# A change to a kernel

A Trainium2 kernel in raw Bass. Each change is traced through the code before it is run; then its result is given, and at the end why.

## The inputs

From the reference program:

~~~python
D_MODEL = 1024
BATCH = 1
SEQ = 512
DEPTH = 2
A_WIDTH = D_MODEL // 2
A_GROUPS = 4
A_GROUP_DIM = A_WIDTH // A_GROUPS
A_CHUNK = 128
HEAD_DIM = 64
B_HEADS = (D_MODEL // 2) // HEAD_DIM
B_KV_HEADS = 2
B_HPG = B_HEADS // B_KV_HEADS
B_WIDTH = B_HEADS * HEAD_DIM
KV_WIDTH = B_KV_HEADS * HEAD_DIM
N_BRANCH = 3
L_CMP = 32
STRIDE_CMP = 16
L_SEL = 64
N_SEL = 16
WINDOW = 256
QBLK = 128
SPLIT_SIZES = (A_WIDTH, A_WIDTH, B_WIDTH, KV_WIDTH, KV_WIDTH, KV_WIDTH, KV_WIDTH, KV_WIDTH, KV_WIDTH, B_HEADS * N_BRANCH)
IN_WIDTH = sum(SPLIT_SIZES)
POOL_WINDOWS = (2, 4, 8, 16)
POOL_GROUPS = 4
POOL_GROUP_DIM = D_MODEL // POOL_GROUPS
N_EXPERT_GROUPS = 4
EXPERTS_PER_GROUP = 8
D_EXPERT = 256
TOP_K_EXPERTS = 2
N_EVEN = (DEPTH + 1) // 2
N_ODD = DEPTH // 2
EPS = 1e-6
NEG_INF = -1e30
FORCE_SCORE = 1e4
kernel_name = 'hybrid_gmlp_nsa_pool_hmoe'
_drawn_inputs = setup_inputs
def setup_inputs(seed: int = 0) -> dict:
    key = jax.random.key(seed)
    keys = iter(jax.random.split(key, 32))
    def nrm(shape, scale):
        return jax.random.normal(next(keys), shape, jnp.float32) * scale
    def gain(shape, noise=0.05):
        return 1.0 + noise * jax.random.normal(next(keys), shape, jnp.float32)
    E, O, L = N_EVEN, N_ODD, DEPTH
    NG, EPG, F = N_EXPERT_GROUPS, EXPERTS_PER_GROUP, D_EXPERT
    return {
        'x': nrm((BATCH, SEQ, D_MODEL), 1.0),
        'mix_norm_even': gain((E, D_MODEL)),
        'w_in': nrm((E, D_MODEL, IN_WIDTH), D_MODEL ** -0.5),
        'a_v_gain': gain((E, A_GROUPS, A_GROUP_DIM)),
        'a_w_s': nrm((E, A_GROUPS, A_CHUNK, A_CHUNK), 0.5 * A_CHUNK ** -0.5),
        'a_b_s': gain((E, A_GROUPS, A_CHUNK), 0.1),
        'q_gain': gain((E, HEAD_DIM)),
        'k_gain': gain((E, N_BRANCH, HEAD_DIM)),
        'cmp_pe': nrm((E, L_CMP, HEAD_DIM), 0.5),
        'w_cmp_k': nrm((E, L_CMP, HEAD_DIM, HEAD_DIM), (L_CMP * HEAD_DIM) ** -0.5),
        'w_cmp_v': nrm((E, L_CMP, HEAD_DIM, HEAD_DIM), (L_CMP * HEAD_DIM) ** -0.5),
        'w_out': nrm((E, D_MODEL, D_MODEL), D_MODEL ** -0.5),
        'mix_norm_odd': gain((O, D_MODEL)),
        'w_pool': nrm((O, POOL_GROUPS, POOL_GROUP_DIM, POOL_GROUP_DIM), POOL_GROUP_DIM ** -0.5),
        'b_pool': nrm((O, POOL_GROUPS, POOL_GROUP_DIM), 0.01),
        'pool_scale': gain((O, D_MODEL), 0.1),
        'ffn_norm': gain((L, D_MODEL)),
        'w_router_group': nrm((L, D_MODEL, NG), D_MODEL ** -0.5),
        'b_router_group': nrm((L, NG), 0.01),
        'w_router_expert': nrm((L, D_MODEL, NG, EPG), D_MODEL ** -0.5),
        'b_router_expert': nrm((L, NG, EPG), 0.01),
        'w_exp_gate': nrm((L, NG, EPG, D_MODEL, F), D_MODEL ** -0.5),
        'w_exp_up': nrm((L, NG, EPG, D_MODEL, F), D_MODEL ** -0.5),
        'w_exp_down': nrm((L, NG, EPG, F, D_MODEL), F ** -0.5),
    }
def setup_inputs(seed=0):
    import zlib
    import numpy as np
    out = dict(_drawn_inputs(seed))
    spreads = {}
    factors = {'a_v_gain': 3.126,
     'k_gain': 3.462,
     'b_pool': 4.148,
     'b_router_group': 3.554,
     'b_router_expert': 2.988}
    for name, (base, spread) in spreads.items():
        noise = np.random.default_rng([zlib.crc32(name.encode()), seed]).standard_normal(out[name].shape)
        drawn = base * np.exp(spread * noise) if base else spread * noise
        out[name] = __import__('jax').numpy.asarray(drawn.astype(out[name].dtype))
    for name, factor in factors.items():
        out[name] = (out[name] * factor).astype(out[name].dtype)
    return out
~~~

## The kernel

This version passes the check below. Parts that the changes do not touch are left out, as marked.

~~~python
import concourse.bass as bass
from concourse import mybir
from contextlib import ExitStack
F32 = mybir.dt.float32
BF16 = mybir.dt.bfloat16
I32 = mybir.dt.int32
ALU = mybir.AluOpType
ACT = mybir.ActivationFunctionType
AX = mybir.AxisListType.X
P = 128
D = 1024
SEQ = 512
NB = SEQ // P
KD = D // P
# ... lines 15 to 17 left out
NH = 8
# ... lines 19 to 28 left out
def build(nc, t):
    ctx = ExitStack()
    with ctx:
        def sb(name, cols, dt=F32, parts=P):
            return ctx.enter_context(nc.sbuf_tensor(name, [parts, cols], dt))
        def sem(name):
            return ctx.enter_context(nc.semaphore(name))
# ... lines 36 to 38 left out
        NORM = sb("norm", 2 * NB * D)
# ... lines 40 to 43 left out
        ident = sb("ident", P)
# ... lines 45 to 64 left out
        gains = sb("gains", 4 * KD)
        r_bias = sb("r_bias", LAYERS * 36)
        w_r = sb("w_r", KD * 36)
# ... lines 68 to 79 left out
        vstd = mix[:, 512:528]
        vrstd = mix[:, 528:544]
# ... lines 82 to 96 left out
        def bank(i):
            return ps[i // 2][:, i % 2, :]
# ... lines 99 to 102 left out
        xT = NORM[:, 4096:8192].rearrange("p (k t) -> p k t", k=KD)
        pooled = NORM[:, 4096:8192].rearrange("p (b k t) -> p b k t", b=NB, k=KD)
# ... lines 105 to 108 left out
        ws_raw = W1[:, 11264:11776].rearrange("p (g s) -> p g s", g=4)
        wsT = W1[:, 11776:12288].rearrange("p (g t) -> p g t", g=4)
        wout = W1[:, 0:8192].rearrange("p (k n) -> p k n", k=KD)
# ... lines 112 to 125 left out
        v_gain = W1[:, 11776:12288]
# ... lines 127 to 129 left out
        sc = NORM[:, 2048:3072].rearrange("p (b h n) -> p b h n", b=NB, h=NH)
        scT = NORM[:, 3072:4096].rearrange("p (g t) -> p g t", g=2)
        pcT = R[:, 5120:6144].rearrange("p (j t) -> p j t", j=8)
        xg = [TMP[:, s * 1024:(s + 1) * 1024] for s in range(2)]
        xgT = TMP[:, 2048:3072].rearrange("p (k t) -> p k t", k=KD)
# ... lines 135 to 137 left out
        rx = [x.rearrange("p (k t) -> p k t", k=KD) for x in xg]
# ... lines 139 to 150 left out
        wg_rows = t["w_exp_gate"].rearrange("l g e (p k) f -> (l g e) p (k f)", k=KD)
        wu_rows = t["w_exp_up"].rearrange("l g e (p k) f -> (l g e) p (k f)", k=KD)
        wd_rows = t["w_exp_down"].rearrange("l g e (p j) d -> (l g e) p (j d)", j=2)
        CH = [("q", 1024, 512), ("kc_vc_ks_vs", 1536, 512), ("kw_vw_gates", 2048, 280),
# ... lines 155 to 161 left out
        s_x = sems("x_loaded", NB)
        s_w = sems("win_loaded", len(CH))
        s_gain = sem("first_gain_loaded")
        s_small = sem("small_loaded")
        s_wr = sem("router_loaded")
        s_wcmp = sem("wcmp_loaded")
        s_ws = sem("ws_loaded")
        s_wout = sem("wout_loaded")
        s_poolw = sem("pool_weights_loaded")
        s_pool0 = sem("pool_consts")
        s_const = sem("consts")
        s_sq = sem("norm_squares")
        s_ms = sem("norm_mean")
        s_sd = sem("norm_std")
        s_rs = sem("norm_rstd")
# ... lines 177 to 181 left out
        s_pe_ = sem("proj_evac")
# ... lines 183 to 187 left out
        s_vn = sem("v_normed")
        s_vg = sem("v_gained")
        s_mt = sem("mix_transposed")
        s_mta = sem("mix_evac_act")
        s_mtv = sem("mix_evac_dve")
# ... lines 193 to 203 left out
        s_c1 = sem("cmp_shifted")
# ... lines 205 to 207 left out
        s_c5 = sem("cmp_prob_evac")
        s_csr = sem("cmp_scoresT_read")
# ... lines 210 to 217 left out
        s_ob = sem("values_read")
        s_yt = sem("mixed_transposed")
        s_yv = sem("mixedT_dve")
# ... lines 221 to 285 left out
        SMALL = 16 * 14
# ... lines 287 to 290 left out
        def out_bank(b, half):
            return bank(7) if b < NB - 1 else bank(2 + half)
# ... lines 293 to 300 left out
        def half(l, i, h):
# ... lines 302 to 324 left out
        def load_router(eng, l):
            wr = w_r[:, :].rearrange("p (k c) -> p k c", k=KD)
            eng.dma_start(wr[:, :, 0:4], t["w_router_group"][l].rearrange("(p k) g -> p k g", k=KD))\
               .then_inc(s_wr, 16)
            eng.dma_start(wr[:, :, 4:36], t["w_router_expert"][l].rearrange("(p k) g e -> p k (g e)", k=KD))\
# ... lines 330 to 332 left out
        def _(sp):
            gn = [t["mix_norm_even"][0], t["ffn_norm"][0], t["mix_norm_odd"][0], t["ffn_norm"][1]]
            def load_gain(n):
# ... lines 336 to 338 left out
                return sp.dma_start(gain_v[:, n, :], gn[n].rearrange("(p k) -> p k", k=KD))
# ... lines 340 to 342 left out
            def load_win(ch):
                _, c0, n = CH[ch]
                dst = win[ch % 2][:, 0:KD * n].rearrange("p (k n) -> p k n", k=KD)
                src = t["w_in"][0].rearrange("(p k) n -> p k n", k=KD)[:, :, c0:c0 + n]
# ... lines 347 to 375 left out
            for n in (1, 2, 3):
                load_gain(n).then_inc(s_small, 16)
            rb = r_bias[:, :].rearrange("p (l c) -> p l c", l=LAYERS)
            sp.dma_start(rb[:, :, 0:4], t["b_router_group"].unsqueeze(0).to_broadcast([P, LAYERS, 4])).then_inc(s_small, 16)
            sp.dma_start(rb[:, :, 4:36], t["b_router_expert"].rearrange("l g e -> l (g e)").unsqueeze(0)
                          .to_broadcast([P, LAYERS, 32])).then_inc(s_small, 16)
            sp.dma_start(v_gain, t["a_v_gain"].rearrange("o g d -> o (g d)").to_broadcast([P, 512])).then_inc(s_small, 16)
            sp.dma_start(kc_gain[:, :], t["k_gain"][0, 0:1, :].to_broadcast([P, HD])).then_inc(s_small, 16)
            with nc.allow_non_contiguous_dma(reason="a few columns of small vectors"):
                for h in range(2):
                    r = slice(HD * h, HD * h + HD)
                    sp.dma_start(q_gain[r, :], t["q_gain"].rearrange("o d -> d o")).then_inc(s_small, 16)
                    sp.dma_start(k_gain[r, :], t["k_gain"][0, 1:3, :].rearrange("r d -> d r")).then_inc(s_small, 16)
                sp.dma_start(b_s[:, :], t["a_b_s"][0].rearrange("g t -> t g")).then_inc(s_small, 16)
                for h in range(2):
                    sp.dma_start(pe[HD * h:HD * h + HD, :], t["cmp_pe"][0].rearrange("l d -> d l")).then_inc(s_small, 16)
            load_router(sp, 0)
            sp.dma_start(ws_raw, t["a_w_s"][0].rearrange("g t s -> t g s")).then_inc(s_ws, 16)
# ... lines 394 to 406 left out
                            sp.dma_start(wcmp[64 * g:64 * g + 64, w], t[name][0].rearrange("l d e -> d l e"))\
                              .then_inc(s_wcmp, 16)
            sp.wait_ge(s_pj, 16)
            for g in range(2):
                rows = t["w_out"][0, 512 + 256 * g:768 + 256 * g, :]
                sp.dma_start(wout[HD * g:HD * g + HD, 4:8, :], rows.rearrange("(i d) n -> d i n", d=HD))\
                  .then_inc(s_wout, 16)
            sp.wait_ge(s_pj, 20)
            sp.dma_start(wout[:, 0:4, :], t["w_out"][0, 0:512, :].rearrange("(k p) n -> p k n", p=P)).then_inc(s_wout, 16)
            for l in range(LAYERS):
                n = 1 + 2 * l
                if l == 0:
                    sp.wait_ge(s_ob, NB)
                    sp.dma_start(w_pool.rearrange("p (g i) e -> p g i e", g=4),
# ... lines 421 to 440 left out
                for i in range(3, MAIN):
                    for h in range(2):
                        sp.wait_ge(s_gud, half(l, i - 3, h if i in HALVED else 1))
# ... lines 444 to 480 left out
                if l == 0:
# ... lines 482 to 484 left out
                    sp.wait_ge(s_gud, half(0, MAIN - 1, 1))
# ... lines 486 to 496 left out
        def _(pool):
            g = nc.gpsimd
            count = [0]
            def link(ins):
                count[0] += 1
                ins.then_inc(s_gp, 1)
                pool.wait_ge(s_gp, count[0])
# ... lines 504 to 508 left out
            g.memset(ident[:, :], 0.0)
# ... lines 510 to 516 left out
            select(ident[:, :], 1.0, 0, [[-1, P]], 1, ALU.not_equal)
            pool.sem_inc(s_const, 1)
            link(g.tensor_copy(identb[:, :], ident[:, :]))
# ... lines 520 to 536 left out
            pool.wait_ge(s_mean, 1)
            g.memset(cmp_in[0][:, :, 31:32], 0.0).then_inc(s_cz, 1)
            g.memset(cmp_in[1][:, :, 31:32], 0.0).then_inc(s_cz, 1)
# ... lines 540 to 549 stand in the diff
            def experts(l):
                def gather_rows(buf, index):
                    return pool.indirect_dma_start(
# ... lines 553 to 601 left out
            def gain_router(l):
                pool.wait_ge(s_wr, 32 * (l + 1))
                wr = w_r[:, :].rearrange("p (k c) -> p k c", k=KD)
                g.tensor_tensor(wr, wr, gain_v[:, 1 + 2 * l, :].unsqueeze(2).to_broadcast([P, KD, 36]), ALU.mult)\
                 .then_inc(s_wrg, 1)
            gain_router(0)
            pool.wait_ge(s_ob, NB)
# ... lines 609 to 619 left out
            for i, w in enumerate((2, 4, 8, 16)):
                for m in (band, band0):
                    select(m[:, i, :], 0.0, 0, [[1, P]], -1)
                    select(m[:, i, :], 0.0, w - 1, [[-1, P]], 1)
                    link(g.tensor_tensor(m[:, i, :], m[:, i, :], ident[:, :], ALU.subtract))
# ... lines 625 to 627 left out
            scale = pool_sc.rearrange("p (g e) -> p g e", g=4)
            for i in range(2):
                wv = w_pool.rearrange("p (g i) e -> p g i e", g=4)[:, :, i, :]
                g.tensor_tensor(wv, wv, scale, ALU.mult).then_inc(s_ps, 1)
# ... lines 632 to 640 left out
        def _(act):
            a = nc.scalar
            count = [0]
            def link(ins):
                count[0] += 1
                ins.then_inc(s_av, 1)
                act.wait_ge(s_av, count[0])
# ... lines 648 to 653 left out
            def norm0():
# ... lines 655 to 659 left out
                for b in (0, 2):
                    a.activation(xs[:, b, :], x3[:, b, :], ACT.Copy, scale=rstd[:, b:b + 1]).then_inc(s_xs[b], 1)
# ... lines 662 to 665 left out
            def rows(n, b):
# ... lines 667 to 671 left out
                a.activation(xs[:, b, :], x3[:, b, :], ACT.Copy,
                             scale=rstd[:, n * NB + b:n * NB + b + 1]).then_inc(s_xs[b], 1)
            def raw_out(l, b):
                act.wait_ge(s_rt, NB * l + b + 1)
                a.activation(rx[b % 2][:, 4:8, :], bank(raw_bank(l, b) + 1).rearrange("p (k t) -> p k t", k=4),
                             ACT.Copy).then_inc(s_rxa, 1)
            def pooled_out(b):
                act.wait_ge(s_pt2, b + 1)
                for k in range(4, 8):
                    ins = a.activation(pooled[:, b, k, :], bank(2 * (b % 2) + 1)[:, (k - 4) * P:(k - 3) * P], ACT.Copy,
                                       scale=gain_v[:, 2, k:k + 1])
# ... lines 683 to 687 left out
            def norm_evac(n):
                for b in range(NB):
                    act.wait_ge(s_tp, 2 * b + 2)
                    for k in range(4):
                        ins = a.activation(xT[:, 4 + k, b * P:(b + 1) * P],
                                           bank(2 * (b % 2) + 1)[:, k * P:(k + 1) * P], ACT.Copy,
                                           scale=gain_v[:, n, 4 + k:5 + k])
# ... lines 695 to 698 left out
            act.wait_ge(s_small, SMALL)
            link(a.activation(q_gain[:, :], q_gain[:, :], ACT.Copy, scale=HD ** -0.5))
            def proj_tile(ch, b):
# ... lines 702 to 704 left out
                if ch == 0:
                    a.activation(q[:, b, :].rearrange("p (i g d) -> p g i d", i=4, g=2),
                                 src.rearrange("p (g i d) -> p g i d", g=2, i=4), ACT.Copy).then_inc(s_pe_, 1)
                elif ch == 1:
                    a.activation(kv[:, b, 0:512], src, ACT.Copy).then_inc(s_pe_, 1)
                elif ch == 2:
                    a.activation(kv[:, b, 512:768], src[:, 0:256], ACT.Copy)
                    a.activation(gate[:, b * 24:(b + 1) * 24], src[:, 256:280], ACT.Exp, scale=-1.0).then_inc(s_pe_, 1)
                else:
                    a.activation(v[:, b, :], src, ACT.Gelu).then_inc(s_pe_, 1)
                    act.wait_ge(s_pe_, i + 1)
# ... lines 716 to 719 left out
            act.wait_ge(s_pe_, 12)
# ... lines 721 to 726 left out
            def q_out(i):
                act.wait_ge(s_mt, 3 + i)
                a.activation(qT[:, i, :], bank((0, 1, 3, 0)[i]), ACT.Copy, scale=q_gain[:, 0:1]).then_inc(s_mta, 1)
            def k_out(r):
                act.wait_ge(s_mt, 7 + r)
                a.activation(kT[:, r, :], bank((1, 3)[r]), ACT.Copy, scale=k_gain[:, r:r + 1]).then_inc(s_mta, 1)
            def gate_rows_out(b):
                act.wait_ge(s_pj, 17 + b)
                a.activation(u[:, b, :], bank(7), ACT.Copy).then_inc(s_pe_, 1)
# ... lines 736 to 749 left out
            a.activation(vstd[:, :], vsq[:, :], ACT.Sqrt).then_inc(s_std, 1)
            a.activation(early_out[:, 0:1], rstd[:, 0:1], ACT.Exp)
            act.wait_ge(s_cs, 1)
            a.activation(scT[:, 0, :], bank(5), ACT.Copy).then_inc(s_csr, 1)
# ... lines 754 to 762 left out
            def values_out(b):
                act.wait_ge(s_pv, b + 1)
                a.activation(xT[:, 4:8, b * P:(b + 1) * P], bank(6).rearrange("p (i t) -> p i t", i=4), ACT.Copy)\
                 .then_inc(s_ob, 1)
            def cmp_probs_out(j):
# ... lines 768 to 773 stand in the diff
            exps(0)
            exps(1)
            gate_rows_out(0)
            for n, un in enumerate(UNITS):
                nb = key_blocks(un)
                act.wait_ge(s_pt, n + 1)
                a.activation(pT[:, n % 2, 0:nb], ps[2][:, :, :].rearrange("p c n -> p (c n)")[:, 0:256 * nb]
# ... lines 781 to 804 stand in the diff
                a.activation(rt["expo"], rt["exin"], ACT.Exp).then_inc(s_r2, 1)
                load_table(ACT.Silu)
            def experts(l):
                n = 1 + 2 * l
                def slots_out():
                    for k in range(4):
                        ins = a.activation(xgT[:, k, :], bank(0)[:, k * P:(k + 1) * P], ACT.Copy,
                                           scale=gain_v[:, n, k:k + 1])
# ... lines 813 to 815 left out
                def hidden_out():
                    return a.activation(hidT, bank(3)[:, 0:2 * P].rearrange("p (j t) -> p j t", j=2), ACT.Copy)
                def rows_out(i):
# ... lines 819 to 823 left out
                    a.activation(ys[i % 2][:, 0:512], bank(4), ACT.Copy).then_inc(s_yr, 1)
                act.wait_ge(s_xp, pair(l, 0))
                slots_out().then_inc(s_xe, 1)
                for i in range(MAIN):
                    act.wait_ge(s_gud, half(l, i, 1))
# ... lines 829 to 838 left out
                    if i == 2:
                        act.wait_ge(s_pmt, l + 1)
                        a.activation(pair_mix, bank(6), ACT.Copy).then_inc(s_pmr, 1)
                    if i == OV:
# ... lines 843 to 845 left out
                        with act.Fori(1, OVER_PAIRS + 1) as j:
                            with act.If(n_over + 1 > j):
# ... lines 848 to 855 left out
                                a.activation(ys[0][:, 0:512], bank(4), ACT.Copy).then_inc(v_act[l], 1)
# ... lines 857 to 862 left out
                for h in range(2):
                    act.wait_ge(s_y, pair(l, MAIN - 1)) if h else act.wait_ge(s_lh, l + 1)
                    a.activation(ys[1][:, 512 * h:512 * h + 512], bank(4 + h), ACT.Copy).then_inc(s_ly, 1)
# ... lines 866 to 912 left out
        def _(dve):
            ve = nc.vector
            count = [0]
            def link(ins):
                count[0] += 1
                ins.then_inc(s_dv, 1)
                dve.wait_ge(s_dv, count[0])
            def tt(out, in0, in1, op):
                return ve.tensor_tensor(out, in0, in1, op)
            def bc(ap, axis, shape):
                return ap.unsqueeze(axis).to_broadcast(shape)
            def norm0():
# ... lines 925 to 927 left out
                ve.reciprocal(rstd[:, 0:NB], std[:, 0:NB]).then_inc(s_rs, 1)
# ... lines 929 to 935 left out
            def rroot(n, b):
                dve.wait_ge(s_sd, stat(n, b))
                c = slice(n * NB + b, n * NB + b + 1)
                ve.reciprocal(rstd[:, c], std[:, c]).then_inc(s_rs, 1)
# ... lines 940 to 943 left out
            def mixer_add(b, half):
                dve.wait_ge(s_op, 2 * b + half + 1)
                dst = x3[:, b, half * 512:half * 512 + 512]
                tt(dst, dst, out_bank(b, half), ALU.add).then_inc(s_x1, 1)
# ... lines 948 to 959 left out
            def pooled_out(b):
                dve.wait_ge(s_pt2, b + 1)
                tt(pooled[:, b, 0:4, :], bank(2 * (b % 2)).rearrange("p (k t) -> p k t", k=4),
                   bc(gain_v[:, 2, 0:4], 2, [P, 4, P]), ALU.mult).then_inc(s_p2v, 1)
# ... lines 964 to 968 left out
            def norm_evac(n):
                for b in range(NB):
                    dve.wait_ge(s_tp, 2 * b + 1)
                    tt(xT[:, 0:4, b * P:(b + 1) * P], bank(2 * (b % 2)).rearrange("p (k t) -> p k t", k=4),
                       bc(gain_v[:, n, 0:4], 2, [P, 4, P]), ALU.mult).then_inc(s_tv, 1)
# ... lines 974 to 976 left out
            dve.wait_ge(s_small, SMALL)
# ... lines 978 to 982 left out
            ve.reciprocal(gate[:, :], gate[:, :])
            dve.wait_ge(s_std, 1)
            link(ve.reciprocal(hrstd[:, :], hstd[:, :]))
            qv = q.rearrange("p b (h d) -> p b h d", d=HD)
            hv = hrstd[:, 0:32].rearrange("p (b h) -> p b h", b=NB)
            for b in range(NB):
                tt(qv[:, b], qv[:, b], bc(hv[:, b], 2, [P, NH, HD]), ALU.mult).then_inc(s_qk_n, 1)
            for r in range(2):
                c0 = 256 + 256 * r
                for b in range(NB):
                    kk = kv[:, b, c0:c0 + 128].rearrange("p (g d) -> p g d", g=2)
                    ks = hrstd[:, 32 + 8 * r + 2 * b:34 + 8 * r + 2 * b]
                    ins = tt(kk, kk, bc(ks, 2, [P, 2, HD]), ALU.mult)
                ins.then_inc(s_qk_n, 1)
            dve.wait_ge(s_cz, 2)
            for r in range(2):
                dve.wait_ge(s_mt, 1 + r)
                link(ve.tensor_copy(rawT[:, r, :], bank(r)))
                dve.sem_inc(s_mtv, 1)
                for half in range(2):
                    src = rawT[:, r, 16 * half:16 * half + 496].rearrange("p (n j) -> p j n", j=16)
                    ins = tt(cmp_in[r][:, 16 * half:16 * half + 16, 0:31], src,
                             bc(pe[:, 16 * half:16 * half + 16], 2, [P, 16, 31]), ALU.add)
                ins.then_inc(s_ci, 1)
            def v_sum(b):
# ... lines 1008 to 1016 stand in the diff
            link(ve.tensor_copy(kcn[0:HD, 0:HD], bank(2)[0:HD, 0:HD]))
            link(tt(kcsq[0:HD, :], kcn[0:HD, 0:HD], kcn[0:HD, 0:HD], ALU.mult))
            link(ve.tensor_reduce(csq[0:HD, 0:1], kcsq[0:HD, :], AX, ALU.add))
# ... lines 1020 to 1026 left out
            link(ve.reciprocal(csq[0:HD, 2:3], csq[0:HD, 1:2]))
# ... lines 1028 to 1036 left out
            c_add = cmp_add[:, :].rearrange("p (b n) -> p b n", b=NB)
            c_01 = cmp_01[:, :].rearrange("p (b n) -> p b n", b=NB)
            scf = sc.rearrange("p b h n -> p (b h) n")
            g4 = gate[:, :].rearrange("p (b h r) -> p b h r", b=NB, h=NH)
# ... lines 1041 to 1047 stand in the diff
                dve.wait_ge(s_c1, 2)
                link(ve.tensor_reduce(cmax[:, :], scf, AX, ALU.max))
                tt(scf, scf, bc(cmax[:, :], 2, [P, NB * NH, 32]), ALU.subtract).then_inc(s_c1, 1)
            def cmp_sum():
                dve.wait_ge(s_c2, 1)
                link(ve.tensor_reduce(csum[:, :], scf[:, :, 0:31], AX, ALU.add))
                for b in range(NB):
                    ins = tt(sc[:, b], sc[:, b], bc(c_01[:, b], 1, [P, NH, 32]), ALU.mult)
                link(ins)
            def cmp_scale():
                link(ve.reciprocal(csum[:, :], csum[:, :]))
                link(tt(csum[:, :].rearrange("p (b h) -> p b h", b=NB), csum[:, :].rearrange("p (b h) -> p b h", b=NB),
                        g4[:, :, :, 0], ALU.mult))
                tt(scf, scf, bc(csum[:, :], 2, [P, NB * NH, 32]), ALU.mult).then_inc(s_c3, 1)
# ... lines 1062 to 1068 stand in the diff
                uu = u[:, :, gg * P:(gg + 1) * P]
                ve.scalar_tensor_tensor(uu, bank((5, 7)[gg % 2]).rearrange("p (c d) -> p c d", c=NB), b_s[:, gg:gg + 1],
                                        uu, ALU.add, ALU.mult).then_inc(s_ya, 1)
            def gated_out(k):
                dve.wait_ge(s_yt, k + 1)
                ve.tensor_copy(xT[:, k, :], bank(5)).then_inc(s_yv, 1)
            def maxes(n):
# ... lines 1076 to 1079 left out
                ins = tt(sp_[:, :, width - P:width], sp_[:, :, width - P:width], bc(mask_causal, 1, [P, 2, P]), ALU.add)
                if br == 1 and b >= 2:
                    ins = tt(sp_[:, :, 0:P], sp_[:, :, 0:P], bc(mask_window, 1, [P, 2, P]), ALU.add)
# ... lines 1083 to 1085 left out
            def scale_probs(n):
# ... lines 1087 to 1090 left out
                link(ve.reciprocal(cf, psum_row[:, 2 * n:2 * n + 2]))
                for h in range(2):
                    pr = prob[:, n % 2, h, 0:width]
                    ins = ve.tensor_scalar(pr, pr, coef[:, 2 * n + h:2 * n + h + 1],
                                           g4[:, b, 4 * h + i, 1 + br:2 + br], ALU.mult, ALU.mult)
                ins.then_inc(s_sc, 1)
            dve.wait_ge(s_const, 2)
# ... lines 1098 to 1104 stand in the diff
                scale_probs(n)
# ... lines 1106 to 1146 stand in the diff
            def route(l):
                lgt = rt["lgt"].rearrange("p (b c) -> p b c", b=NB)
                n = 1 + 2 * l
                dve.wait_ge(s_lg, NB * (l + 1))
                dve.wait_ge(s_rs, stat(n, NB - 1))
                link(tt(lgt, bank(LOGIT_BANK[l])[:, 0:144].rearrange("p (b c) -> p b c", b=NB),
                        bc(rstd[:, n * NB:(n + 1) * NB], 2, [P, NB, 36]), ALU.mult))
                link(tt(lgt, lgt, bc(r_bias[:, l * 36:(l + 1) * 36], 1, [P, NB, 36]), ALU.add))
                def first_max(src, n, mx, eq, tmp, mi, hot):
                    v3 = lambda ap: ap.rearrange("p (b n) -> p b n", b=NB)
                    link(ve.tensor_reduce(mx, src, AX, ALU.max))
                    link(tt(v3(eq), src, bc(mx, 2, [P, NB, n]), ALU.is_equal))
                    link(ve.scalar_tensor_tensor(v3(tmp), v3(eq), -64.0, bc(col32[:, 0:n], 1, [P, NB, n]),
                                                 ALU.mult, ALU.add))
                    link(ve.tensor_reduce(mi, v3(tmp), AX, ALU.min))
                    link(tt(v3(hot), v3(tmp), bc(mi, 2, [P, NB, n]), ALU.is_equal))
                first_max(lgt[:, :, 0:4], 4, rt["gmax"], rt["eq4"], rt["t4"], rt["gmin"], rt["ghot"])
                tt(rt["exin"][:, 0:16].rearrange("p (b n) -> p b n", b=NB), lgt[:, :, 0:4],
                   bc(rt["gmax"], 2, [P, NB, 4]), ALU.subtract)
# ... lines 1166 to 1168 left out
                link(tt(prod, le, bc(ghot, 3, [P, NB, 4, 8]), ALU.mult))
# ... lines 1170 to 1177 left out
                for c, h in enumerate((rt["h1"], rt["h2"])):
                    ins = tt(O[:, c], bc(h.rearrange("p (b e) -> p b e", b=NB), 2, [P, NB, 4, 8]),
                             bc(ghot, 3, [P, NB, 4, 8]), ALU.mult)
# ... lines 1181 to 1187 left out
                link(ve.reciprocal(weight[:, 0:4], rt["p1"]))
# ... lines 1189 to 1199 left out
                link(tt(v3(rt["A"]), v3(rank), bc(slot0[:, :], 1, [P, NB, NE]), ALU.add))
                link(tt(v3(rt["ge"]), v3(rt["ge"]), bc(rt["B"], 1, [P, NB, NE]), ALU.mult))
                link(tt(rt["A"], rt["A"], rt["ge"], ALU.add))
                link(tt(rt["pS"].rearrange("p (c n) -> p c n", c=2), rt["O"].rearrange("p (c n) -> p c n", c=2),
                        bc(rt["A"], 1, [P, 2, 128]), ALU.mult))
# ... lines 1205 to 1213 left out
                link(tt(OCh, bc(col32[:, 0:PAIRS], 1, [P, 8, PAIRS]), bc(rt["pc"], 2, [P, 8, PAIRS]), ALU.is_equal))
                tt(OC[:, :, 0, :], OCh, bc(tok_lo[:, :], 2, [P, 8, PAIRS]), ALU.mult)
                tt(OC[:, :, 1, :], OCh, bc(tok_hi[:, :], 2, [P, 8, PAIRS]), ALU.mult)
                link(tt(OA, bc(col128[:, :], 1, [P, 8, P]), bc(rt["pm"], 2, [P, 8, P]), ALU.is_equal))
# ... lines 1218 to 1229 left out
                tt(tb[0:1], bc(rt["B"][0:1, :], 1, [1, MAX_OVER, NE]), bc(col32[0:1, 0:MAX_OVER], 2, [1, MAX_OVER, NE]),
# ... lines 1231 to 1248 left out
            def experts(l):
                n = 1 + 2 * l
                def slots_out():
                    return tt(xgT[:, 4:8, :], bank(1).rearrange("p (k t) -> p k t", k=4),
                              bc(gain_v[:, n, 4:8], 2, [P, 4, P]), ALU.mult)
# ... lines 1254 to 1344 left out
        def _(pe_):
            te = nc.tensor
            mm = te.matmul
            def norm_transpose(n):
                for b in range(NB):
# ... lines 1350 to 1353 left out
                    xv = xs[:, b, :].rearrange("p (c k) -> p k c", k=KD)
                    for k in range(KD):
                        ins = te.transpose(bank(2 * (b % 2) + k // 4)[:, (k % 4) * P:(k % 4 + 1) * P],
                                           xv[:, k, :], ident[:, :])
                        if k % 4 == 3:
                            ins.then_inc(s_tp, 1)
            def keep_warm(n, o):
                for _ in range(n):
                    mm(o, identb, masks[:, 0:512], start=True, stop=True)
            def raw_rows(l, b):
# ... lines 1364 to 1366 left out
                xv = x3[:, b, :].rearrange("p (c k) -> p k c", k=KD)
                for k in range(KD):
                    ins = te.transpose(bank(raw_bank(l, b) + k // 4)[:, (k % 4) * P:(k % 4 + 1) * P], xv[:, k, :],
                                       ident[:, :])
                ins.then_inc(s_rt, 1)
            def logits(l, b):
                wr = w_r[:, :].rearrange("p (k c) -> p k c", k=KD)
# ... lines 1374 to 1376 left out
                for k in range(KD):
                    ins = mm(bank(LOGIT_BANK[l])[:, b * 36:(b + 1) * 36], rx[b % 2][:, k, :], wr[:, k, :],
                             start=(k == 0), stop=(k == KD - 1))
# ... lines 1380 to 1384 left out
            def project(ch, b):
                n = CH[ch][2]
                w = win[ch % 2][:, 0:KD * n].rearrange("p (k n) -> p k n", k=KD)
# ... lines 1388 to 1390 left out
                if i >= 4:
                    pe_.wait_ge(s_pe_, i - 3)
                for k in range(KD):
                    ins = mm(bank(4 + i % 4)[:, 0:n], xT[:, k, b * P:(b + 1) * P], w[:, k, :],
                             start=(k == 0), stop=(k == KD - 1))
                ins.then_inc(s_pj, 1)
            def transpose_blocks(o, src, c0):
                for b in range(NB):
                    ins = te.transpose(o[:, b * P:(b + 1) * P], src[:, b, c0:c0 + P], ident[:, :])
# ... lines 1400 to 1403 left out
            pe_.wait_ge(s_pe_, 8)
# ... lines 1405 to 1409 left out
            pe_.wait_ge(s_mtv, 1)
            transpose_blocks(bank(0), q, 0)
            pe_.wait_ge(s_mtv, 2)
# ... lines 1413 to 1429 left out
            pe_.wait_ge(s_mta, 3)
            transpose_blocks(bank(3), kv, 512)
            project(3, 3)
# ... lines 1433 to 1446 stand in the diff
                f = first_key(br, b)
                nb = key_blocks(UNITS[n])
                if n >= 2:
# ... lines 1450 to 1455 left out
            def cmp_scores():
                pe_.wait_ge(s_kv, 1)
                pe_.wait_ge(s_pe_, 16)
                for i in range(4):
                    for g in range(2):
                        r = slice(HD * g, HD * g + HD)
                        ins = mm(bank(5 + g)[32 * i:32 * i + 32, :], kcT[r, :], qT[r, i, :], start=True, stop=True,
# ... lines 1463 to 1476 stand in the diff
                    pe_.wait_ge(s_c3, 1)
                else:
                    pe_.wait_ge(s_c5, 1)
                for j in range(4 * half, 4 * half + 4):
                    b, g = j // 2, j % 2
                    ins = te.transpose(bank(5)[:, (j % 4) * P:(j % 4 + 1) * P],
                                       sc[:, b, 4 * g:4 * g + 4, :].rearrange("p h n -> p (h n)"), ident[:, :])
# ... lines 1484 to 1498 stand in the diff
                  .then_inc(s_zd, 1)
            def gated_rows(k):
                if k < 2:
                    pe_.wait_ge(s_ya, 3 + k)
                elif k == 2:
                    pe_.wait_ge(s_yv, 1)
                else:
                    pe_.wait_ge(s_yc, 1)
# ... lines 1507 to 1566 stand in the diff
                br, b, i = un
                f, nb = first_key(br, b), key_blocks(un)
                if n + 2 < len(UNITS):
                    scores(n + 2)
                pe_.wait_ge(s_sc, n + 1)
                for a in range(nb):
                    for h in range(2):
                        ins = te.transpose(bank(4 + a // 2)[:, (a % 2) * 256 + h * P:(a % 2) * 256 + (h + 1) * P],
                                           prob[:, n % 2, h, a * P:(a + 1) * P], ident[:, :])
# ... lines 1576 to 1583 stand in the diff
                for a in range(nb):
                    for h in range(2):
                        vc = 384 + 256 * br + h * HD
                        mm(bank(6)[HD * h:HD * h + HD, i * P:(i + 1) * P], kv[:, f + a, vc:vc + HD],
                           pT[:, n % 2, a, h, :], start=False, stop=False)
                if n % 8 == 7:
                    pe_.wait_ge(s_c5, 2)
                    for i in range(4):
                        for h in range(2):
                            ins = mm(bank(6)[HD * h:HD * h + HD, i * P:(i + 1) * P], v_cmp[:, i, h, :],
# ... lines 1594 to 1605 stand in the diff
            logits(0, 2)
            logits(0, 3)
            def route(l):
                keep_warm(20, bank(7))
# ... lines 1610 to 1620 left out
                keep_warm(20, bank(4))
# ... lines 1622 to 1627 left out
            def experts(l):
                def slots_in(x):
                    xv = x.rearrange("p (c k) -> p k c", k=KD)
                    for k in range(KD):
                        ins = te.transpose(bank(k // 4)[:, (k % 4) * P:(k % 4 + 1) * P], xv[:, k, :], ident[:, :])
                    return ins
                def gate_up(w, ks):
                    for k in ks:
                        for a in range(2):
                            ins = mm(bank(2)[64 * a:64 * a + 64, :], xgT[:, k, 64 * a:64 * a + 64],
                                     gu[w][:, a, :, k * FE:(k + 1) * FE], start=(k == 0), stop=(k == KD - 1))
                    return ins
                def hidden_in():
                    hv = hid.rearrange("p (c j) -> p j c", j=2)
                    for jj in range(2):
                        ins = te.transpose(bank(3)[:, jj * P:(jj + 1) * P], hv[:, jj, :], ident[:, :])
                    return ins
                def down(w, half):
                    for jj in range(2):
                        for a in range(2):
                            c0 = jj * D + half * 512
                            ins = mm(bank(4 + half)[64 * a:64 * a + 64, :], hidT[:, jj, 64 * a:64 * a + 64],
                                     dn[w][:, a, c0:c0 + 512], start=(jj == 0), stop=(jj == 1))
# ... lines 1651 to 1665 left out
                def down_pair(i):
                    w = SLOTS[l][i % 3]
                    pe_.wait_ge(s_he, pair(l, i))
                    pe_.wait_ge(s_dnl[w], 32 * slot_fill(l, i))
                    if i:
# ... lines 1671 to 1677 stand in the diff
                    if i < OV:
                        transpose_pair(i + 1)
                    if i:
                        down_pair(i - 1)
                    if i == 2:
                        pe_.wait_ge(s_pm, l + 1)
                        for b in range(NB):
                            ins = te.transpose(bank(6)[:, b * P:(b + 1) * P], pair_mix[:, b * P:(b + 1) * P], ident[:, :])
# ... lines 1686 to 1691 left out
                with pe_.Fori(1, OVER_PAIRS + 1) as j:
                    with pe_.If(n_over + 1 > j):
# ... lines 1694 to 1698 left out
                        gate_up(w, range(KD)).then_inc(v_pe[l], 1)
# ... lines 1700 to 1733 left out
            def pool_rows(b):
# ... lines 1735 to 1738 left out
                for c in range(KD):
# ... lines 1740 to 1758 left out
            keep_warm(18, bank(0))
# ... lines 1760 to 1798 left out
~~~

## The check

Each version is built for the chip and then run in the instruction-level simulator with its race detector on. The run must end, and the outputs must be finite and agree with the reference within bounds. A version can fail by a data race, a semaphore race, a deadlock, NaN or inf, wrong values, a read of memory that it has not written, or a refusal by the build. The simulator fills memory that was never written with NaN and refuses most reads of bytes that still belong to an earlier tile.

## Change 1, to the kernel above

~~~diff
--- before.py
+++ after.py
@@ -540,10 +540,6 @@
             pool.wait_ge(s_cm, 1)
             g.memset(v_cmp, 0.0).then_inc(s_cz, 1)
             g.memset(zero_w, 0.0).then_inc(s_cz, 1)
-            pool.wait_ge(s_small, SMALL)
-            for b in range(NB):
-                pool.wait_ge(s_vn, b + 1)
-                g.tensor_tensor(v[:, b, :], v[:, b, :], v_gain, ALU.mult).then_inc(s_vg, 1)
             pool.wait_ge(s_mtv, 3)
             g.affine_select(out=wsT, in_=wsT, compare_op=ALU.is_ge, fill=0.0, base=0,
                             pattern=[[0, 4], [1, P]], channel_multiplier=-1).then_inc(s_wsm, 1)
@@ -768,6 +764,12 @@
                 act.wait_ge(s_c4, j + 1)
                 a.activation(pcT[:, 4 * j:4 * j + 4, :], bank(5).rearrange("p (j t) -> p j t", j=4), ACT.Copy)\
                  .then_inc(s_c5, 1)
+            def v_norm(b):
+                act.wait_ge(s_vn, 1)
+                for gg in range(4):
+                    vv = v[:, b, gg * P:(gg + 1) * P]
+                    ins = a.activation(vv, vv, ACT.Copy, scale=vrstd[:, 4 * b + gg:4 * b + gg + 1])
+                ins.then_inc(s_vn, 1)
             def gated_out(k):
                 act.wait_ge(s_yt, k + 1)
                 a.activation(xT[:, k, :], bank(7), ACT.Copy).then_inc(s_yc, 1)
@@ -781,24 +783,26 @@
                              .rearrange("p (a h t) -> p a h t", h=2, t=P), ACT.Copy).then_inc(s_pa, 1)
                 if n + 2 < len(UNITS):
                     exps(n + 2)
-                if n in (1, 3, 5):
-                    gate_rows_out((n + 1) // 2)
-                if n == 3:
+                if n < 4:
+                    v_norm(n)
+                if n == 2:
                     act.wait_ge(s_c1, 3)
                     a.activation(sc, sc, ACT.Exp).then_inc(s_c2, 1)
+                if n in (2, 5, 8):
+                    gate_rows_out((n + 1) // 3)
+                if n == 5:
+                    cmp_probs_out(0)
                 if n == 6:
-                    cmp_probs_out(0)
-                if n == 7:
                     cmp_probs_out(1)
                 if n % 8 == 7:
                     values_out(un[1])
-                if n == 8:
+                if n == 9:
                     act.wait_ge(s_pe_, 20)
                     a.activation(u, u, ACT.Gelu).then_inc(s_pe_, 1)
                     a.activation(early_out[:, 1:2], rstd[:, 0:1], ACT.Exp)
-                if n == 11:
+                if n == 12:
                     gated_out(1)
-                if n == 12:
+                if n == 13:
                     gated_out(3)
             def route(l):
                 act.wait_ge(s_r1, l + 1)
@@ -1008,9 +1012,9 @@
                 dve.wait_ge(s_vs, b + 1)
                 return ve.tensor_reduce(vsq[:, 4 * b:4 * b + 4], v_squares[:, b].rearrange("p (g d) -> p g d", d=P),
                                         AX, ALU.add)
-            def v_norm(b):
-                vv = v[:, b, :].rearrange("p (g d) -> p g d", g=4)
-                tt(vv, vv, bc(vrstd[:, 4 * b:4 * b + 4], 2, [P, 4, P]), ALU.mult).then_inc(s_vn, 1)
+            def v_gained(b):
+                dve.wait_ge(s_vn, b + 2)
+                tt(v[:, b, :], v[:, b, :], v_gain, ALU.mult).then_inc(s_vg, 1)
             v_sum(0)
             v_sum(1)
             dve.wait_ge(s_cm, 1)
@@ -1041,7 +1045,7 @@
             def cmp_mask(j):
                 dve.wait_ge(s_cst, j + 1)
                 for b in (2 * j, 2 * j + 1):
-                    ins = tt(sc[:, b], bank(5)[:, (b % 2) * 256:(b % 2) * 256 + 256].rearrange("p (h n) -> p h n", h=NH),
+                    ins = tt(sc[:, b], bank(5 + j)[:, (b % 2) * 256:(b % 2) * 256 + 256].rearrange("p (h n) -> p h n", h=NH),
                              bc(c_add[:, b], 1, [P, NH, 32]), ALU.add)
                 ins.then_inc(s_c1, 1)
             def cmp_shift():
@@ -1062,7 +1066,7 @@
             def spatial_out():
                 dve.wait_ge(s_mt, 9)
                 dve.wait_ge(s_vg, NB)
-                ve.tensor_copy(wsT, bank(7).rearrange("p (g t) -> p g t", g=4)).then_inc(s_mtv, 1)
+                ve.tensor_copy(wsT, bank(5).rearrange("p (g t) -> p g t", g=4)).then_inc(s_mtv, 1)
             def gated(gg):
                 dve.wait_ge(s_pe_, 21)
                 dve.wait_ge(s_zd, gg + 1)
@@ -1098,7 +1102,7 @@
             maxes(0)
             maxes(1)
             dve.wait_ge(s_std, 3)
-            link(ve.reciprocal(vrstd[:, :], vstd[:, :]))
+            ve.reciprocal(vrstd[:, :], vstd[:, :]).then_inc(s_vn, 1)
             dve.wait_ge(s_cs, 1)
             ve.tensor_copy(scT[:, 1, :], bank(6)).then_inc(s_csr, 1)
             for n in range(len(UNITS)):
@@ -1106,41 +1110,42 @@
                 if n + 2 < len(UNITS):
                     maxes(n + 2)
                 if n == 0:
-                    v_norm(0)
-                    v_norm(1)
+                    cmp_mask(0)
+                    cmp_mask(1)
                 if n == 1:
-                    cmp_mask(0)
-                    v_norm(2)
+                    cmp_shift()
                 if n == 2:
-                    cmp_mask(1)
-                    v_norm(3)
+                    v_gained(0)
                 if n == 3:
-                    cmp_shift()
+                    cmp_sum()
                 if n == 4:
-                    cmp_sum()
+                    cmp_scale()
                 if n == 5:
-                    cmp_scale()
+                    v_gained(1)
+                    v_gained(2)
                 if n == 6:
+                    v_gained(3)
+                if n == 8:
                     spatial_out()
-                if n == 9:
+                if n == 10:
                     gated(0)
                     gated(1)
-                if n == 10:
+                if n == 11:
                     gated(2)
                     gated(3)
-                if n == 11:
+                if n == 12:
                     gated_out(0)
-                if n == 12:
+                if n == 13:
                     gated_out(2)
-                if n == 14:
+                if n == 16:
                     mixer_add(0, 0)
-                if n == 16:
+                if n == 19:
                     mixer_add(0, 1)
-                if n == 18:
+                if n == 21:
                     mixer_add(1, 0)
-                if n == 22:
+                if n == 23:
                     mixer_add(1, 1)
-                if n == 26:
+                if n == 27:
                     mixer_add(2, 0)
                 if n == 30:
                     mixer_add(2, 1)
@@ -1433,14 +1438,14 @@
             pe_.wait_ge(s_kn, 1)
             pe_.wait_ge(s_vb, 1)
             te.transpose(bank(2)[:, 0:64], kcn[0:64, :], ident[0:64, 0:64]).then_inc(s_kt, 1)
-            def gate_rows(b, half):
+            def gate_rows(b, k0, k1):
                 w = win[0].rearrange("p (k n) -> p k n", k=KD)
-                if half == 0:
+                if k0 == 0:
                     pe_.wait_ge(s_w[4], 16)
                     pe_.wait_ge(s_pe_, 16 + b)
-                for k in range(4 * half, 4 * half + 4):
+                for k in range(k0, k1):
                     ins = mm(bank(7), xT[:, k, b * P:(b + 1) * P], w[:, k, :], start=(k == 0), stop=(k == KD - 1))
-                if half:
+                if k1 == KD:
                     ins.then_inc(s_pj, 1)
             def scores(n):
                 br, b, i = UNITS[n]
@@ -1463,14 +1468,11 @@
                                  tile_position=(HD * g, 32 * i))
                 ins.then_inc(s_cs, 1)
             def cmp_scores_back(j):
-                if j == 0:
-                    pe_.wait_ge(s_csr, 2)
-                else:
-                    pe_.wait_ge(s_c1, 1)
+                pe_.wait_ge(s_csr, 2)
                 for b in (2 * j, 2 * j + 1):
                     for g in range(2):
                         c0 = (b % 2) * 256 + g * P
-                        ins = te.transpose(bank(5)[:, c0:c0 + P], scT[:, g, b * P:(b + 1) * P], ident[:, :])
+                        ins = te.transpose(bank(5 + j)[:, c0:c0 + P], scT[:, g, b * P:(b + 1) * P], ident[:, :])
                 ins.then_inc(s_cst, 1)
             def cmp_probs(half):
                 if half == 0:
@@ -1484,15 +1486,15 @@
                 ins.then_inc(s_c4, 1)
             def spatial_weights():
                 pe_.wait_ge(s_ws, 16)
-                pe_.wait_ge(s_pe_, 20)
+                pe_.wait_ge(s_c5, 2)
                 for gg in range(4):
-                    ins = te.transpose(bank(7)[:, gg * P:(gg + 1) * P], ws_raw[:, gg, :], ident[:, :])
+                    ins = te.transpose(bank(5)[:, gg * P:(gg + 1) * P], ws_raw[:, gg, :], ident[:, :])
                 ins.then_inc(s_mt, 1)
             def spatial(gg):
                 if gg == 0:
                     pe_.wait_ge(s_wsm, 1)
                     pe_.wait_ge(s_vg, NB)
-                    pe_.wait_ge(s_c5, 2)
+                    pe_.wait_ge(s_pe_, 20)
                 if gg >= 2:
                     pe_.wait_ge(s_ya, gg - 1)
                 mm(bank((5, 7)[gg % 2]), wsT[:, gg, :], v[:, :, gg * P:(gg + 1) * P], start=True, stop=True)\
@@ -1507,60 +1509,61 @@
                 for b in range(NB):
                     ins = te.transpose(bank((5, 7)[k % 2])[:, b * P:(b + 1) * P], u[:, b, k * P:(k + 1) * P], ident[:, :])
                 ins.then_inc(s_yt, 1)
-            def out_proj(b, half, part):
-                if part == 0:
-                    pe_.wait_ge(s_wout, 48)
+            def out_proj(b, half, j0, j1):
+                if j0 == 0:
+                    pe_.wait_ge(s_wout, 32)
                     pe_.wait_ge(s_ob, b + 1)
-                    pe_.wait_ge(s_yv, 2)
                     pe_.wait_ge(s_yc, 2)
                     if b < NB - 1 and 2 * b + half:
                         pe_.wait_ge(s_x1, 2 * b + half)
-                for k in (range(4, 8) if part == 0 else range(4)):
+                for j in range(j0, j1):
+                    k = (j + 4) % KD
+                    if k == 0:
+                        pe_.wait_ge(s_wout, 48)
+                        pe_.wait_ge(s_yv, 2)
                     ins = mm(out_bank(b, half), xT[:, k, b * P:(b + 1) * P], wout[:, k, half * 512:(half + 1) * 512],
-                             start=(k == 4), stop=(k == 3))
-                if part:
+                             start=(j == 0), stop=(j == KD - 1))
+                if j1 == KD:
                     ins.then_inc(s_op, 1)
             def between(n):
-                if n < 6:
-                    gate_rows(1 + n // 2, n % 2)
-                if n == 1:
-                    cmp_scores_back(0)
-                if n == 2:
-                    cmp_scores_back(1)
+                if n < 9:
+                    gate_rows(1 + n // 3, (0, 3, 6)[n % 3], (3, 6, 8)[n % 3])
+                if n == 5:
+                    cmp_probs(0)
                 if n == 6:
-                    cmp_probs(0)
+                    cmp_probs(1)
+                if n == 8:
                     spatial_weights()
-                if n == 7:
-                    cmp_probs(1)
                 if n == 9:
+                    pe_.wait_ge(s_pe_, 20)
+                    keep_warm(8, bank(7))
+                if n == 10:
                     spatial(0)
                     spatial(1)
-                if n == 10:
+                if n == 11:
                     spatial(2)
                     spatial(3)
-                if n == 11:
+                if n == 12:
                     gated_rows(0)
                     gated_rows(1)
-                if n == 12:
+                if n == 13:
                     gated_rows(2)
                     gated_rows(3)
-                if 13 <= n <= 16:
-                    out_proj(0, (n - 13) // 2, (n - 13) % 2)
-                if n in (17, 18):
-                    out_proj(1, 0, n - 17)
-                if n in (21, 22):
-                    out_proj(1, 1, n - 21)
-                if n in (25, 26):
-                    out_proj(2, 0, n - 25)
-                if n in (29, 30):
-                    out_proj(2, 1, n - 29)
-            gate_rows(0, 0)
+                if 14 <= n <= 19:
+                    out_proj(0, (n - 14) // 3, (0, 3, 6)[(n - 14) % 3], (3, 6, 8)[(n - 14) % 3])
+                if 20 <= n <= 23:
+                    out_proj(1, (n - 20) // 2, (0, 4)[n % 2], (4, 8)[n % 2])
+                if 25 <= n <= 30:
+                    out_proj(2, (n - 25) // 3, (0, 3, 6)[(n - 25) % 3], (3, 6, 8)[(n - 25) % 3])
+            gate_rows(0, 0, 4)
             pe_.wait_ge(s_mta, 6)
             pe_.wait_ge(s_kv, 1)
             scores(0)
             scores(1)
             cmp_scores()
-            gate_rows(0, 1)
+            gate_rows(0, 4, 8)
+            cmp_scores_back(0)
+            cmp_scores_back(1)
             pe_.wait_ge(s_cz, 4)
             pe_.wait_ge(s_csr, 2)
             for n, un in enumerate(UNITS):
@@ -1576,8 +1579,7 @@
                 ins.then_inc(s_pt, 1)
                 between(n)
                 if n % 8 == 0:
-                    if b:
-                        pe_.wait_ge(s_ob, b)
+                    pe_.wait_ge(s_ob, b) if b else pe_.wait_ge(s_c1, 2)
                     for h in range(2):
                         mm(bank(6)[HD * h:HD * h + HD, :], zero_w, masks[:, 0:512], start=True, stop=False)
                 pe_.wait_ge(s_pa, n + 1)
@@ -1594,12 +1596,10 @@
                                      pcT[:, 2 * b + h, :], start=False, stop=(i == 3))
                     ins.then_inc(s_pv, 1)
             raw_rows(0, 0)
-            out_proj(3, 0, 0)
-            out_proj(3, 0, 1)
+            out_proj(3, 0, 0, 8)
             raw_rows(0, 1)
             logits(0, 0)
-            out_proj(3, 1, 0)
-            out_proj(3, 1, 1)
+            out_proj(3, 1, 0, 8)
             raw_rows(0, 2)
             logits(0, 1)
             raw_rows(0, 3)
@@ -1671,7 +1671,7 @@
                         pe_.wait_ge(s_yr, 2 * pair(l, i - 1) - 2 * l)
                     down(w, 0)
                     down(w, 1).then_inc(s_y, 1)
-                keep_warm(36, bank(0))
+                keep_warm(46 if l == 0 else 34, bank(0))
                 transpose_pair(0)
                 for i in range(OV + 1):
                     gate_up_pair(i)
~~~

### Trace

1. Hunks in order.
- Pool: the loop that multiplies `v` by `v_gain` goes, with its waits on `s_small` and `s_vn`.
- ACT: new `v_norm(b)` scales `v` by `vrstd`; loop slots move for the `sc` exponential, `gate_rows_out`, `cmp_probs_out`, the Gelu and `gated_out`.
- DVE: `v_norm` becomes `v_gained` (`s_vn`, `s_vg`); `cmp_mask(j)` reads bank 5+j; `spatial_out` reads bank 5; the `vrstd` reciprocal increments `s_vn`; slots move.
- PE: `gate_rows` goes in thirds; `cmp_scores_back(j)` writes bank 5+j before the loop; `spatial_weights` uses bank 5; `out_proj` gets ranges and splits its `s_wout` wait into 32 and 48; a warm-up on bank 7 at n=9; unit 0 waits `s_c1` 2 before bank 6 is zeroed; another warm-up count changes.

2. Which waits went with the removed Pool loop? `s_small` at SMALL also covered `gain_v[:, 1 + 2 * l, :]`, which Pool reads in `gain_router`, itself waiting only on `s_wr`. Pool still runs `pool.wait_ge(s_mtv, 3)` first. The third `s_mtv` is the copy in `spatial_out`, and DVE ran `dve.wait_ge(s_small, SMALL)` long before it. That chain orders the gain load before Pool's read. DVE's new read of `v_gain` sits behind the same wait.

3. `s_vn` now has two incrementing engines. DVE's reciprocal makes it 1; ACT's `v_norm(0)` begins with `act.wait_ge(s_vn, 1)`, so ACT's increments to 2..5 can only come afterwards. `v_gained(b)` waits b+2: 2 for b=0, 5 for b=3. No other increment can stand in. The four ACT copies per block have one increment, on the last, and ScalarE is strict FIFO; `scale=vrstd[:, 4*b+gg:...]` is a [P,1] operand, which is legal.

4. Slots for `v`: ACT does `v_norm` 0..3 at n=0..3; DVE does `v_gained(0)` at n=2, (1),(2) at n=5, (3) at n=6. ACT n=0 depends on `maxes(2)`, DVE's n=0, so nothing turns round. `wsT` and `v_gain` are the same bytes, `W1[:, 11776:12288]`; `spatial_out` at n=8 first waits `s_vg` NB, after all four `v_gained`. The overwrite therefore follows the last read.

5. Banks 5 and 6. `cmp_scores` fills both; ACT reads 5, DVE reads 6, each giving one `s_csr`. Both `cmp_scores_back` calls wait for 2 before overwriting. DVE's `cmp_mask(0)` and `(1)` at n=0 take `s_c1` to 1 and 2. PE's unit 0 waits `s_c1` 2 before the zeroing matmul in bank 6. DVE reaches that point after `maxes(2)`, whose `scores(2)` PE issues at the top of n=0, ahead of the wait. No cycle.

6. Does the probability transpose, `bank(4 + a // 2)`, hit bank 5 meanwhile? Units come in eights per block (`values_out(un[1])` at n%8==7). With causal blocks, the first two groups need at most 2 key blocks, bank 4 only; bank 5 first enters at n=16. By then `s_sc` 17 lies after DVE's `gated_out(2)` at n=13, the last bank 5 read. `key_blocks` itself is left out, but this agrees with `width` and mask use.

7. Compression chain: `cmp_shift` DVE n=1 (`s_c1` 3); ACT exponential n=2; `cmp_sum` n=3; `cmp_scale` n=4 (`s_c3`); PE `cmp_probs(0)` n=5; ACT out n=5; PE `cmp_probs(1)` n=6 waiting `s_c5` 1; ACT out n=6. Each producer is at an earlier or equal slot whose own waits are earlier still.

8. Gate rows: `s_pj` reaches 17 before the loop, 18 at n=2, 19 at n=5, 20 at n=8. ACT waits for 17, then at n=2 for 18, n=5 for 19, n=8 for 20. PE starts block 1 at n=0 on `s_pe_` 17 (before ACT's loop), block 2 at n=3 on 18 (ACT n=2), block 3 at n=6 on 19 (ACT n=5). `values_out(0)` at n=7 overwrites columns 0:128 of `xT[:, 4:8]`, whose gate rows finished before the loop.

9. Spatial part: `spatial_weights` at n=8 waits `s_c5` 2, so bank 5 is read out. The warm-up at n=9 waits `s_pe_` 20, so bank 7 is read out. `spatial(0)` waits `s_wsm` 1, which follows DVE's copy from bank 5. `gated` 0,1 at n=10 give `s_ya` 1,2 to `spatial(2)`, `(3)` at n=11; `gated_rows(2)`, `(3)` at n=13 wait for the copies out of banks 5 and 7 at n=12. These close.

10. `out_proj` counts: (0,0) n=14..16, add n=16; (0,1) n=17..19, add n=19; (1,0) n=20,21, add 21; (1,1) n=22,23, add 23; (2,0) n=25..27, add 27; (2,1) n=28..30, add 30. `s_x1` waits 1,2,3,4,5 are each met by the preceding add. Range (0,3),(3,6),(6,8) covers j 0..7, `start` at j=0, `stop` at 7. In range (3,6), j=4 gives k=0, so the second waits occur there. Bank 7 is free after `s_yc` 2.

11. Which increments can meet `pe_.wait_ge(s_wout, 32)`? Three DMAs post to that semaphore: two for `wout[HD*g:..., 4:8, :]` after `s_pj` 16, then, after only `sp.wait_ge(s_pj, 20)`, one for `wout[:, 0:4, :]`. Each adds 16, total 48. `s_pj` 20 comes at PE n=8, while the wait of 32 is at n=14, so all three can be in flight at that wait.

12. Does issue on one SP queue order them? The Trainium skill's DMA page says completion is not FIFO per issuing engine, and that a shared semaphore's intermediate count can be filled by a later DMA's early completions. So 32 can be the first DMA's 16 plus early increments of the third DMA in place of some of the second's, with the second's rows 64..127 of k=4..7 still landing; PE then reads `wout[:, 4, ...]`. Nothing between the DMAs waits on `s_wout`, and `s_ob`, `s_yc` say nothing of them. The former wait of 48 was the full count and had no such ambiguity. The wait is thus met by different increments.

13. `keep_warm(46 if l == 0 else 34, bank(0))` changes only a repeat count on the same bank, and `l` is the argument of `experts`.

14. Ranking: slot order, banks and `s_vn` close. The fault is the partial wait `s_wout` 32, on increments of three unordered DMAs; it appears as a semaphore race whichever values land. The forecast is a report of a semaphore race at that wait; the doubt is whether the detector takes DMAs of one queue as ordered.

Verdict before the run: it fails with a semaphore race (chance of passing: 30 in 100).

### Result

The version failed with a semaphore race.

~~~text
SemaphoreRace: PE (I-3948) waits for semaphore $114 wout_loaded >= 32, which can be met by SP (I-96) (incremented it to 16), SP (I-97) (incremented it to 32) and also by SP (I-97) (incremented it to 32), SP (I-99) (incremented it to 48): on hardware the wait may pass after either.
~~~

## Trying a fix

Steps 11 and 12 found this: PE's I-3948 waits for wout_loaded >= 32, and SP's I-99 can stand in for I-97. I-99 must be ordered after both counted increments; an SP wait for 32 before that load supplies this and keeps PE's split waits.

~~~diff
--- before.py
+++ after.py
@@ -413,4 +413,5 @@
                   .then_inc(s_wout, 16)
             sp.wait_ge(s_pj, 20)
+            sp.wait_ge(s_wout, 32)
             sp.dma_start(wout[:, 0:4, :], t["w_out"][0, 0:512, :].rearrange("(k p) n -> p k n", p=P)).then_inc(s_wout, 16)
             for l in range(LAYERS):
~~~

The third load now starts only after both increments counted by 32, so neither PE's wait nor the new SP wait can be met by it; 48 remains the full count. SP waits only on loads it has already issued, so no cycle arises. The remaining risk is another fault among the moved banks or the left-out lines, hidden until now; the printed chains of s_vn, s_c1 and s_pe_ close, which makes a pass likely. Chance of passing: 84 in 100.

The patched version passed the check.

The run confirms that ordering the third load after the count of 32 removes the reported race; the patched version was not run on a chip. The cause's "I-99 can stand in for I-97" is step 12's pair; in the message I-99 stands in for I-96. The "must" in the try is stricter than the rule: I-99 ordered after PE's wait would be safe too. The patch cures the fault. It gives up overlap between the third load and the first two; a second semaphore declared beside `s_wout` would keep it.

## Why change 1 failed

The deciding rule is in the DMA page of the Trainium skill: while DMAs that share a semaphore are in flight, only the full count shows that all have landed. The former wait for 48 was that total, which protected the reads of `wout`. By that page a chip could be harmed too: the matmul may read stale rows. That was not run.

The trace in hindsight. Steps 11 and 12 decided it. The substitution that step 12 gives, the third for the second, is as possible as the one in the message.

Step 1 is false in "`gate_rows` goes in thirds" for block 0, which runs as `gate_rows(0, 0, 4)` and `gate_rows(0, 4, 8)`; only blocks 1 to 3 go in ranges of 3, 3 and 2. Nothing depended on it.

Step 6 rests on `UNITS` and `key_blocks`, which are left out, as it partly says.

The doubt in step 14 is settled: the detector does not take the completion increments of DMAs of one SP queue as ordered. The patched version leaves the slots, banks and `s_vn` use of steps 3 to 10 as they were.

To carry over. When a wait asks for less than the full count of a semaphore shared by several DMAs, check that each increment that it does not count is ordered after the wait, or after the increments that it counts. If one is ordered after neither, issue order on one queue does not say whose increments filled the count.
